# Splitting the chunked-state recurrence into separate update and read-out steps, with PE and VectorE work reordered around it

A Trainium2 kernel in raw Bass, reviewed for correctness before it was run.

## The reference

~~~python
import jax, jax.numpy as jnp
from jax import lax
import numpy as np
D_MODEL = 1024
BATCH = 1
SEQ = 1024
DEPTH = 1
DEC_BATCH = 8
DEC_SEQ = 1
PAST_LEN = 8192
PAGE_SIZE = 128
D_MIX = D_MODEL
C_A = D_MIX // 2
C_B = D_MIX - C_A
HEAD_A = 64
H_A = C_A // HEAD_A
LORA_DECAY = 32
LORA_AAA = 32
LORA_GATE = 96
N_SHIFT = 3 * C_A + LORA_DECAY + LORA_AAA + LORA_GATE
N_IN = N_SHIFT + 2 * C_B
SPLIT_A = (C_A, 2 * C_A, 3 * C_A, 3 * C_A + LORA_DECAY, 3 * C_A + LORA_DECAY + LORA_AAA)
CONV_W = 4
LRU_BLOCKS = 8
LRU_BW = C_B // LRU_BLOCKS
LRU_C = 8.0
N_GROUPS = 4
EXP_PER_GROUP = 4
N_EXPERTS = N_GROUPS * EXP_PER_GROUP
TOP_K = 2
D_EXPERT = 256
ALPHA = (2 * DEPTH) ** 0.25
BETA = (8 * DEPTH) ** -0.25
LN_EPS = 1e-5
GN_EPS = 64e-5
kernel_name = "hymba_rwkv7_rglru_hmoe_deepnorm_step"
def _layer_norm(x, eps=LN_EPS):
    xf = x.astype(jnp.float32)
    mu = jnp.mean(xf, -1, keepdims=True)
    var = jnp.mean(jnp.square(xf - mu), -1, keepdims=True)
    return (xf - mu) * lax.rsqrt(var + eps)
def _token_shift(p, p_prev, mu):
    prev = jnp.concatenate([p_prev[:, None, :], p[:, :-1]], axis=1)
    return p + (prev - p) * mu
def _wkv7_scan(r, decay, k, v, a_vec, b_vec, s0):
    def step(s, inp):
        r_t, w_t, k_t, v_t, a_t, b_t = inp
        sa = jnp.einsum('bhij,bhj->bhi', s, a_t)
        s = s * w_t[:, :, None, :] + sa[..., None] * b_t[:, :, None, :] + v_t[..., None] * k_t[:, :, None, :]
        return s, jnp.einsum('bhij,bhj->bhi', s, r_t)
    xs = tuple(jnp.moveaxis(t, 1, 0) for t in (r, decay, k, v, a_vec, b_vec))
    s_T, ys = lax.scan(step, s0, xs)
    return jnp.moveaxis(ys, 0, 1), s_T
def _rglru_scan(a, u, h0):
    def step(h, inp):
        a_t, u_t = inp
        h = a_t * h + u_t
        return h, h
    h_T, hs = lax.scan(step, h0, (jnp.moveaxis(a, 1, 0), jnp.moveaxis(u, 1, 0)))
    return jnp.moveaxis(hs, 0, 1), h_T
def _causal_conv(x, buf, w, b):
    T = x.shape[1]
    xp = jnp.concatenate([buf.astype(x.dtype), x], axis=1)
    y = b + xp[:, 0:T] * w[0]
    for j in range(1, CONV_W):
        y = y + xp[:, j:j + T] * w[j]
    return y, xp[:, T:]
def _time_mix(h, h_prev, s_wkv, conv_buf, lru_h, p):
    B, T, _ = h.shape
    f32 = jnp.float32
    P = h @ p['w_in']
    p_prev = h_prev.astype(h.dtype) @ p['w_in'][:, :N_SHIFT]
    xs = _token_shift(P[..., :N_SHIFT], p_prev, p['mu_shift'])
    r, k, v, wd, ad, gd = jnp.split(xs, SPLIT_A, axis=-1)
    w_log = -jax.nn.softplus(-(p['w0'] + jnp.tanh(wd) @ p['w_decay_up'])) - 0.5
    decay = jnp.exp(-jnp.exp(w_log.astype(f32)))
    a = jax.nn.sigmoid(p['a0'] + ad @ p['w_a_up'])
    g = jax.nn.sigmoid(gd) @ p['w_g_up']
    def heads(t):
        return t.reshape(B, T, H_A, HEAD_A).astype(f32)
    kk = heads(k * p['k_k'])
    kk = kk / jnp.maximum(jnp.sqrt(jnp.sum(kk * kk, -1, keepdims=True)), 1e-12)
    k = k * (1 + (a - 1) * p['k_a'])
    r_h, k_h, v_h, a_h = heads(r), heads(k), heads(v), heads(a)
    y_a, s_new = _wkv7_scan(r_h, heads(decay), k_h, v_h, -kk, kk * a_h, s_wkv.astype(f32))
    mu = jnp.mean(y_a, -1, keepdims=True)
    var = jnp.mean(jnp.square(y_a - mu), -1, keepdims=True)
    y_a = ((y_a - mu) * lax.rsqrt(var + GN_EPS)).reshape(B, T, C_A) * p['lnx_gain'] + p['lnx_bias']
    bonus = jnp.sum(r_h * k_h * p['r_k'], -1, keepdims=True) * v_h
    y_a = (y_a + bonus.reshape(B, T, C_A)) * g
    gate_b = P[..., N_SHIFT:N_SHIFT + C_B]
    rec_b = P[..., N_SHIFT + C_B:]
    xc, conv_new = _causal_conv(rec_b, conv_buf, p['conv_w'], p['conv_b'])
    xcb = xc.reshape(B, T, LRU_BLOCKS, LRU_BW)
    r_t = jax.nn.sigmoid(jnp.einsum('btnc,ncd->btnd', xcb, p['w_rgate']).reshape(B, T, C_B) + p['b_rgate'])
    i_t = jax.nn.sigmoid(jnp.einsum('btnc,ncd->btnd', xcb, p['w_igate']).reshape(B, T, C_B) + p['b_igate'])
    log_a = -LRU_C * r_t.astype(f32) * jax.nn.softplus(-p['lru_lambda'].astype(f32))
    mult = jnp.sqrt(-jnp.expm1(2.0 * log_a))
    u = mult * (i_t * xc).astype(f32)
    hs, lru_new = _rglru_scan(jnp.exp(log_a), u, lru_h.astype(f32))
    y_b = hs * jax.nn.gelu(gate_b.astype(f32))
    y = jnp.concatenate([y_a, y_b], axis=-1).astype(h.dtype) @ p['w_out']
    return y, s_new, h[:, -1], conv_new, lru_new
def _hier_moe(h, p):
    B, T, D = h.shape
    f32 = jnp.float32
    t = h.reshape(B * T, D)
    gl = (t @ p['w_router_group'] + p['b_router_group']).astype(f32)
    gp = jax.nn.softmax(gl, -1)
    gi = jnp.argmax(gl, -1)
    p_grp = jnp.take_along_axis(gp, gi[:, None], -1)
    el = (t @ p['w_router_expert'] + p['b_router_expert']).astype(f32).reshape(-1, N_GROUPS, EXP_PER_GROUP)
    el = jnp.take_along_axis(el, gi[:, None, None], 1)[:, 0]
    top_v, top_i = lax.top_k(jax.nn.softmax(el, -1), TOP_K)
    top_v = top_v / jnp.sum(top_v, -1, keepdims=True) * p_grp
    eid = gi[:, None] * EXP_PER_GROUP + top_i
    comb = jnp.sum(jax.nn.one_hot(eid, N_EXPERTS, dtype=f32) * top_v[..., None], 1)
    hid = jax.nn.silu(jnp.einsum('nd,edf->nef', t, p['w_exp_gate'])) * jnp.einsum('nd,edf->nef', t, p['w_exp_up'])
    y = jnp.einsum('nef,efd->nd', hid * comb[..., None].astype(hid.dtype), p['w_exp_down'])
    return y.reshape(B, T, D)
def _post_norm(z, gain, bias, dtype):
    return (_layer_norm(z) * gain + bias).astype(dtype)
def _layer(x, c, s_wkv, s_shift, s_conv, s_lru, p):
    mod = jax.nn.silu(c) @ p['w_ada'] + p['b_ada']
    sh1, sc1, g1, sh2, sc2, g2 = jnp.split(mod[:, None, :], 6, axis=-1)
    h = (_layer_norm(x) * (1 + sc1) + sh1).astype(x.dtype)
    y, s_wkv, s_shift, s_conv, s_lru = _time_mix(h, s_shift, s_wkv, s_conv, s_lru, p)
    x = _post_norm(ALPHA * x + (1 + g1) * y, p['ln1_gain'], p['ln1_bias'], x.dtype)
    h = (_layer_norm(x) * (1 + sc2) + sh2).astype(x.dtype)
    x = _post_norm(ALPHA * x + (1 + g2) * _hier_moe(h, p), p['ln2_gain'], p['ln2_bias'], x.dtype)
    return x, s_wkv, s_shift, s_conv, s_lru
def _trunk(x, c, st_wkv, st_shift, st_conv, st_lru, layers):
    wkv, shf, cnv, lru = [], [], [], []
    for l in range(DEPTH):
        x, a, b, d, e = _layer(x, c, st_wkv[l], st_shift[l], st_conv[l], st_lru[l], layers[l])
        wkv.append(a); shf.append(b); cnv.append(d); lru.append(e)
    return x, jnp.stack(wkv), jnp.stack(shf), jnp.stack(cnv), jnp.stack(lru)
def setup_inputs(seed: int = 0) -> dict:
    key = jax.random.key(seed)
    ks = iter(jax.random.split(key, 48))
    f32 = jnp.float32
    def nrm(shape, s):
        return jax.random.normal(next(ks), shape, f32) * s
    Dm = D_MODEL
    u = jax.random.uniform(next(ks), (DEPTH, C_B), f32, 0.9, 0.999)
    base = u ** (1.0 / LRU_C)
    lam = jnp.log(base) - jnp.log1p(-base)
    return {
        'x_prompt': nrm((BATCH, SEQ, Dm), 1.0),
        'x_sample': nrm((DEC_BATCH, DEC_SEQ, Dm), 1.0),
        'c_prompt': nrm((BATCH, Dm), 1.0),
        'c_sample': nrm((DEC_BATCH, Dm), 1.0),
        'state_wkv': nrm((DEPTH, DEC_BATCH, H_A, HEAD_A, HEAD_A), 0.5),
        'state_shift': nrm((DEPTH, DEC_BATCH, Dm), 1.0),
        'state_conv': nrm((DEPTH, DEC_BATCH, CONV_W - 1, C_B), 1.0),
        'state_lru': nrm((DEPTH, DEC_BATCH, C_B), 1.0),
        'w_ada': nrm((DEPTH, Dm, 6 * Dm), 0.1 * Dm ** -0.5),
        'b_ada': nrm((DEPTH, 6 * Dm), 0.01),
        'w_in': nrm((DEPTH, Dm, N_IN), Dm ** -0.5),
        'mu_shift': jax.random.uniform(next(ks), (DEPTH, N_SHIFT), f32),
        'w0': jax.random.uniform(next(ks), (DEPTH, C_A), f32, -5.0, 0.0),
        'w_decay_up': nrm((DEPTH, LORA_DECAY, C_A), 0.1),
        'a0': nrm((DEPTH, C_A), 0.1),
        'w_a_up': nrm((DEPTH, LORA_AAA, C_A), 0.5 * LORA_AAA ** -0.5),
        'w_g_up': nrm((DEPTH, LORA_GATE, C_A), LORA_GATE ** -0.5),
        'k_k': 1.0 + nrm((DEPTH, C_A), 0.1),
        'k_a': 1.0 + nrm((DEPTH, C_A), 0.1),
        'r_k': nrm((DEPTH, H_A, HEAD_A), 0.1),
        'lnx_gain': 1.0 + nrm((DEPTH, C_A), 0.05),
        'lnx_bias': nrm((DEPTH, C_A), 0.01),
        'conv_w': nrm((DEPTH, CONV_W, C_B), CONV_W ** -0.5),
        'conv_b': nrm((DEPTH, C_B), 0.01),
        'w_rgate': nrm((DEPTH, LRU_BLOCKS, LRU_BW, LRU_BW), LRU_BW ** -0.5),
        'b_rgate': nrm((DEPTH, C_B), 0.01),
        'w_igate': nrm((DEPTH, LRU_BLOCKS, LRU_BW, LRU_BW), LRU_BW ** -0.5),
        'b_igate': nrm((DEPTH, C_B), 0.01),
        'lru_lambda': lam,
        'w_out': nrm((DEPTH, D_MIX, Dm), BETA * D_MIX ** -0.5),
        'ln1_gain': 1.0 + nrm((DEPTH, Dm), 0.05),
        'ln1_bias': nrm((DEPTH, Dm), 0.01),
        'w_router_group': nrm((DEPTH, Dm, N_GROUPS), Dm ** -0.5),
        'b_router_group': nrm((DEPTH, N_GROUPS), 0.01),
        'w_router_expert': nrm((DEPTH, Dm, N_EXPERTS), Dm ** -0.5),
        'b_router_expert': nrm((DEPTH, N_EXPERTS), 0.01),
        'w_exp_gate': nrm((DEPTH, N_EXPERTS, Dm, D_EXPERT), Dm ** -0.5),
        'w_exp_up': nrm((DEPTH, N_EXPERTS, Dm, D_EXPERT), Dm ** -0.5),
        'w_exp_down': nrm((DEPTH, N_EXPERTS, D_EXPERT, Dm), BETA * D_EXPERT ** -0.5),
        'ln2_gain': 1.0 + nrm((DEPTH, Dm), 0.05),
        'ln2_bias': nrm((DEPTH, Dm), 0.01),
    }
def reference(x_prompt, x_sample, c_prompt, c_sample, state_wkv, state_shift, state_conv, state_lru,
              w_ada, b_ada, w_in, mu_shift, w0, w_decay_up, a0, w_a_up, w_g_up, k_k, k_a, r_k,
              lnx_gain, lnx_bias, conv_w, conv_b, w_rgate, b_rgate, w_igate, b_igate, lru_lambda,
              w_out, ln1_gain, ln1_bias, w_router_group, b_router_group, w_router_expert,
              b_router_expert, w_exp_gate, w_exp_up, w_exp_down, ln2_gain, ln2_bias):
    layers = [dict(w_ada=w_ada[l], b_ada=b_ada[l], w_in=w_in[l], mu_shift=mu_shift[l], w0=w0[l],
                   w_decay_up=w_decay_up[l], a0=a0[l], w_a_up=w_a_up[l], w_g_up=w_g_up[l],
                   k_k=k_k[l], k_a=k_a[l], r_k=r_k[l], lnx_gain=lnx_gain[l], lnx_bias=lnx_bias[l],
                   conv_w=conv_w[l], conv_b=conv_b[l], w_rgate=w_rgate[l], b_rgate=b_rgate[l],
                   w_igate=w_igate[l], b_igate=b_igate[l], lru_lambda=lru_lambda[l], w_out=w_out[l],
                   ln1_gain=ln1_gain[l], ln1_bias=ln1_bias[l], w_router_group=w_router_group[l],
                   b_router_group=b_router_group[l], w_router_expert=w_router_expert[l],
                   b_router_expert=b_router_expert[l], w_exp_gate=w_exp_gate[l],
                   w_exp_up=w_exp_up[l], w_exp_down=w_exp_down[l], ln2_gain=ln2_gain[l],
                   ln2_bias=ln2_bias[l]) for l in range(DEPTH)]
    bp = x_prompt.shape[0]
    z_wkv = jnp.zeros((DEPTH, bp, H_A, HEAD_A, HEAD_A), jnp.float32)
    z_shift = jnp.zeros((DEPTH, bp, D_MODEL), x_prompt.dtype)
    z_conv = jnp.zeros((DEPTH, bp, CONV_W - 1, C_B), x_prompt.dtype)
    z_lru = jnp.zeros((DEPTH, bp, C_B), jnp.float32)
    y_prompt, wkv_p, shift_p, conv_p, lru_p = _trunk(x_prompt, c_prompt, z_wkv, z_shift, z_conv, z_lru, layers)
    y_sample, wkv_s, shift_s, conv_s, lru_s = _trunk(x_sample, c_sample, state_wkv, state_shift,
                                                     state_conv, state_lru, layers)
    return (y_prompt, y_sample, wkv_p, shift_p, conv_p, lru_p, wkv_s, shift_s, conv_s, lru_s)
_drawn_inputs = setup_inputs
def setup_inputs(seed=0):
    import zlib
    import numpy as np
    out = dict(_drawn_inputs(seed))
    spreads = {}
    factors = {'lnx_gain': 4.399,
     'lnx_bias': 30.898,
     'b_rgate': 24.857,
     'b_igate': 8.0,
     'ln1_bias': 4.086,
     'b_router_group': 6.608,
     'b_router_expert': 21.952,
     'ln2_bias': 5.162}
    for name, (base, spread) in spreads.items():
        noise = np.random.default_rng([zlib.crc32(name.encode()), seed]).standard_normal(out[name].shape)
        drawn = base * np.exp(spread * noise) if base else spread * noise
        out[name] = __import__('jax').numpy.asarray(drawn.astype(out[name].dtype))
    for name, factor in factors.items():
        out[name] = (out[name] * factor).astype(out[name].dtype)
    return out
~~~

## The kernel before

This version passed the check below.

Parts that the change does not touch are left out, as marked.

~~~python
from contextlib import ExitStack
import numpy as np
import concourse.bass as bass
from concourse import mybir
ALU = mybir.AluOpType
ACT = mybir.ActivationFunctionType
F32 = mybir.dt.float32
I32 = mybir.dt.int32
U32 = mybir.dt.uint32
AX_X = mybir.AxisListType.X
P = 128
D_MODEL = 1024
KC = D_MODEL // P
SEQ = 1024
DEC = 8
NTOK = SEQ + DEC
NCOL = NTOK + DEC
NJ = 4
HEAD = 64
CHUNK = 64
HALF = 512
GRP = 256
PAD = 3
NEXP = 16
DEXP = 256
ALPHA = 2 ** 0.25
DECAY = float(np.exp(-0.5))
LN_EPS = 1e-5
GN_EPS = 64e-5
COLS = [(0, 348), (348, 348), (696, 344)]
NMOD = 2048
COLT = 32
NCT = 4
STEPS = 20
NTILE = NCT * STEPS
FIRST = [int(STEPS * c / (NTOK * 2 / NEXP / COLT + 0.5)) for c in range(NCT)]
TILES = [(i * P, P) for i in range(SEQ // P)] + [(SEQ, DEC)]
ORDER = (0, 1, 2, 3, 4, 5, 6, 8, 7)
SPOT = 7
LAST = tuple(range(9))
(MU_R, MU_K, MU_V, W0, A0, K_K, K_A, R_K, LNX_G, LNX_B, CW0, CW1, CW2, CW3, C_BIAS, B_RG, B_IG,
 LAM) = range(18)
NPRM = 18
ARENA = 53200
class Signal:
    def __init__(self, ctx, nc, name):
        self.sem = ctx.enter_context(nc.semaphore(name))
# ... lines 48 to 51 left out
def build(nc, x_all, c_t, shift_t, wkv0, conv0, lru0, state_conv, w_ada, b_ada, w_in, w_lo, prm, mu_lo,
          w_a_up, w_gw_up, w_rg, w_ig, w_out, ln_rows, w_rt, b_rt, w_gu, w_dn,
          y_all, wkvp_o, wkvs_o, shift_o, conv_o, convs_o, lru_o):
    lane_scr = nc.dram_tensor("lane_scr", (64, 1024), F32, kind="Internal").ap()
    q_scr = nc.dram_tensor("q_scr", (6, 32, P), F32, kind="Internal").ap()
    y_scr = nc.dram_tensor("y_scr", (32, P), F32, kind="Internal").ap()
    mod_scr = nc.dram_tensor("mod_scr", (4, 9, D_MODEL), F32, kind="Internal").ap()
    h2_scr = nc.dram_tensor("h2_scr", (NTOK, D_MODEL), F32, kind="Internal").ap()
    slot_scr = nc.dram_tensor("slot_scr", (STEPS * P, D_MODEL), F32, kind="Internal").ap()
    with ExitStack() as ctx:
        def sb(name, shape, stack=ctx):
            return stack.enter_context(nc.sbuf_tensor(name, shape, F32))
        def sem(name):
            return ctx.enter_context(nc.semaphore(name))
        ps = ctx.enter_context(nc.psum_tensor("ps", [P, 8, 512], F32))
        arena = ctx.enter_context(nc.sbuf_tensor("arena", [P, ARENA], F32))
# ... lines 68 to 102 left out
        S = v3(take(2 * HEAD), 2)
# ... lines 104 to 164 left out
        SAMP = {}
# ... lines 166 to 240 left out
        GB = 5888
# ... lines 242 to 283 left out
        PLACES = [[(c, slice(CHUNK * (c ^ a), CHUNK * (c ^ a) + CHUNK)) for c in range(2)] for a in range(2)]
# ... lines 285 to 340 left out
        SN = NJ * DEC
# ... lines 342 to 383 left out
        V, A, T, G = nc.vector, nc.scalar, nc.tensor, nc.gpsimd
        HV = {**h, **g_, **samp}
        YG = [(ld_yg[0], 0), (ld_yg[1], 0), (ld_xg[0], 16 * STEPS // 2), (ld_xg[1], 16 * STEPS // 2),
              (HV["s_stored"], 16), (HV["s_ystored"], 16), (HV["s_yrow"], 16), (row_stored, 16 * 8), (HV["s_rows"], 16 * 7)]
        HT_DVE, HT_ACT = (0, 1, 3, 4, 6), (2, 5, 7)
# ... lines 389 to 653 left out
        def _(pe):
# ... lines 655 to 684 left out
            def project_chunk(n, c, lhs, rows, amid=None):
# ... lines 686 to 692 left out
                for k in range(KC):
                    if k == KC // 2 and amid:
                        amid(c)
                    mm = T.matmul(ps[0:rows, c, 0:w], lhs(k), hT[:, k, c0:c0 + w],
                                  start=(k == 0), stop=(k == KC - 1))
                mm.then_inc(win_mm, 1)
# ... lines 699 to 716 left out
            for c in range(3):
                c0, w = COLS[c]
                pe.wait_ge(win_out, c + 1)
                for m in range(2):
                    for g in range(4):
                        k = 2 * g + m
                        mm = T.matmul(ps[32 * g:32 * g + 32, c, 0:w], wlo[:, k, 128:160], hT[:, k, c0:c0 + w],
                                      start=(m == 0), stop=(m == 1))
                mm.then_inc(win_mm, 1)
                pe.wait_ge(ld_ada[(3 + c) % 2], 16 * ((3 + c) // 2 + 1))
                mod_mms(3 + c, ada[(3 + c) % 2])
            for c in range(3):
                c0, w = COLS[c]
                pe.wait_ge(win_out, 3 + c + 1)
                T.matmul(ps[0:32, 3 + c, 0:w], fold_lo, pad4[:, PAD + c0:PAD + c0 + w], start=True,
                         stop=True).then_inc(ad_mm, 1)
            pe.wait_ge(ld_const, 16 * 9)
            pe.wait_ge(ld_samp, 16 * 4)
            for j in range(NJ):
# ... lines 736 to 805 left out
                for hf in range(2):
                    it = 2 * j + hf
                    t0 = PAD + hf * HALF
                    AR0, AR1, bb, k2, Bh, Kh, eP, rkp = kept[hf]
                    AR = ARs[hf]
                    def heads():
                        for a in range(2):
                            for hh in range(2):
                                yield hh, a, slice(HEAD * hh, HEAD * hh + HEAD)
                    def stage(g, name, waits, products, last=True):
                        gi = 2 * it + g
                        for w in waits:
                            pe.wait_ge(HV[w], gi + 1)
                        for out, lhs, rhs in products:
                            mm = T.matmul(out, lhs, rhs, start=True, stop=True)
                        if last:
                            mm.then_inc(HV[name], 1)
                    def zunit(g, b):
                        return grp[g].bank(b)[:, 0:256].rearrange("p (w h t) -> p w h t", w=2, h=2)
                    def chunks():
                        for hh in range(2):
# ... lines 827 to 830 left out
                    def toks(g, a):
                        return slice(grp[g].c0 + P * a, grp[g].c0 + P * a + P)
                    def grams(m, n, g, src):
                        q = grp[g]
                        for hh, a, r in heads():
                            mm = T.matmul(q.bank(2 * n + hh)[:, 256 * a:256 * a + 256], src[r, toks(g, a)],
# ... lines 837 to 842 left out
                    else:
                        pe.wait_ge(HV["y_roots"], 2 * it)
                        grams(1, 0, 1, bb)
                        pe.wait_ge(HV["half_done"], it)
                    grams(hf, 1, 1, k2)
                    def turn(m, g):
                        q = grp[g]
                        AR0_, Bh_, Kh_ = kept[m][0], kept[m][4], kept[m][5]
                        v0 = PAD + m * HALF + q.c0
                        pe.wait_ge(HV["ak_out"], 4 * j + 2 * m + g + 1)
                        for a in range(2):
# ... lines 854 to 864 left out
                    for g in range(2):
                        q = grp[g]
                        stage(g, "akv_mm", ("tok_out",),
                              [(q.bank(2 + a)[at_, r], q.ak[t_, hh, a, 0, t_], q.vtok[t_, a, r])
                               for hh, a, r, t_, at_ in chunks()])
                    pe.wait_ge(p_in, 80 * (j + 1))
                    for g in range(2):
                        q = grp[g]
                        stage(g, "u_mm", ("dt_out", "akv_out"),
                              [(zunit(g, a)[t_, :, hh], pinv(hf, g)[at_, hh, a, at_], q.z[at_, :, a, hh])
                               for hh, a, r, t_, at_ in chunks()])
                    for g in range(2):
                        q = grp[g]
                        stage(g, "w_mm", ("u_out",),
                              [(zunit(g, 2 + a)[at_, :, hh], q.dtg[t_, hh, a, 0, t_], q.u[t_, :, a, hh])
                               for hh, a, r, t_, at_ in chunks()])
                    for g in range(2):
                        q = grp[g]
                        stage(g, "z_mm", ("w_out",),
                              [(zunit(g, a)[t_, :, hh], pinv(hf, g)[at_, hh, a, at_], q.z[at_, :, a, hh])
                               for hh, a, r, t_, at_ in chunks()])
                    for g in range(2):
                        q = grp[g]
                        stage(g, "rt_mm", ("z_out",),
                              [(q.bank(0)[r, P * a:P * a + P], q.z[:, 0, a, hh, :], q.dtg[:, hh, a, 1, :])
                               for hh, a, r in heads()] +
                              [(q.bank(2 + c)[r, HEAD * a:HEAD * a + HEAD], q.zt[HEAD * c:HEAD * c + HEAD, 0, a, r],
                                q.btok[HEAD * c:HEAD * c + HEAD, a, r]) for hh, a, r in heads() for c in range(2)], False)
                        for a in range(2):
                            for last, left, right in ((False, q.btok, q.zt[:, 1]), (True, q.ktok, q.vtok)):
                                for hh in range(2):
                                    r = slice(HEAD * hh, HEAD * hh + HEAD)
                                    for c in range(2):
                                        t_ = slice(HEAD * c, HEAD * c + HEAD)
                                        mm = T.matmul(q.bank(2 + c)[r, 128 + HEAD * a:128 + HEAD * a + HEAD],
                                                      left[t_, a, r], right[t_, a, r], start=not last, stop=last,
                                                      skip_group_check=True)
                        mm.then_inc(HV["rt_mm"], 1)
                    def y_products(g):
                        q = grp[g]
                        for hh, a, r in heads():
                            T.matmul(q.bank(1)[r, P * a:P * a + P], q.z[:, 1, a, hh, :], q.dtg[:, hh, a, 1, :],
                                     start=(a == 0), stop=False, skip_group_check=True)
                        for hh, a, r in heads():
                            T.matmul(q.bank(1)[r, P * a:P * a + P], q.vtok[:, a, r], q.ak[:, hh, a, 1, :],
                                     start=False, stop=False, skip_group_check=True)
                    def state_step(g, n):
                        q = grp[g]
                        gi = 2 * it + g
                        if n == 0:
                            pe.wait_ge(HV["tt_out"], gi + 1)
                            pe.wait_ge(HV["rh_out"], gi + 1)
                        cur = 4 * gi + n
                        if cur % 16 == 0:
                            pe.wait_ge(s_zero, j + 1)
                        if cur:
                            pe.wait_ge(state_out, cur)
                        out = q.bank(0)[:, 256 + HEAD * (n % 2):256 + HEAD * (n % 2) + HEAD]
                        for hh in range(2):
                            r = slice(HEAD * hh, HEAD * hh + HEAD)
                            mm = T.matmul(out[r], q.tt[r, n, :], S[r, n % 2, :], start=True, stop=True)
                        mm.then_inc(state_mm, 1)
                        for hh in range(2):
                            r = slice(HEAD * hh, HEAD * hh + HEAD)
                            mm = T.matmul(q.bank(1)[r, HEAD * n:HEAD * n + HEAD], S[r, n % 2, :], q.rh[r, HEAD * n:HEAD * n + HEAD],
                                     start=False, stop=(n == 3), skip_group_check=True)
                        if n == 3:
                            mm.then_inc(HV["y_mm"], 1)
                    y_products(0)
                    state_step(0, 0)
                    y_products(1)
                    for n in range(1, 4):
                        state_step(0, n)
                    state_step(1, 0)
                    pe.wait_ge(HV["y_out"], 2 * it + 1)
                    if hf == 0:
                        grams(1, 0, 0, kept[1][2])
                    elif j < NJ - 1:
                        keys_chunk(j + 1, 0)
                    state_step(1, 1)
                    state_step(1, 2)
                    if hf == 0:
                        grams(1, 1, 0, kept[1][3])
                    state_step(1, 3)
                    T.matmul(bank[6], g_up[:, js], pgd[:, t0:t0 + HALF], start=True, stop=True)
                    pe.wait_ge(HV["y_out"], 2 * it + 2)
                    pe.wait_ge(state_out, 8 * (it + 1))
                    T.matmul(bank[4], blk_mean, Y, start=True, stop=True).then_inc(HV["y_turns"], 1)
                    if hf and j < NJ - 1:
                        keys_chunk(j + 1, 1)
                    pe.wait_ge(HV["y_roots"], 2 * it + 1)
                    for n in range(4):
                        mm = T.matmul(bank[5][:, 2 * n:2 * n + 2], tmp[:, P * n:P * n + P], one_head(blk_mean),
                                      start=True, stop=True)
                    mm.then_inc(HV["y_turns"], 1)
                    if hf == 0:
                        turn(1, 0)
                    if hf and j < NJ - 1:
                        keys_chunk(j + 1, 2)
                    pe.wait_ge(HV["y_sums"], 2 * it + 2)
                    for n in range(4):
                        for hh in range(2):
                            mm = T.matmul(bank[7][HEAD * hh:HEAD * hh + HEAD, P * n:P * n + P],
                                          gnorm[:, 2 * n + hh:2 * n + hh + 1].to_broadcast([P, HEAD]), ident,
                                          start=True, stop=True)
                    mm.then_inc(HV["y_turns"], 1)
            pe.wait_ge(HV["half_done"], 2 * NJ)
            for b_, lhs, rhs in ((4, w_up, pwd), (5, a_up, pad_), (6, g_up, pgd)):
                for j in range(NJ):
                    mm = T.matmul(bank[b_][:, DEC * j:DEC * j + DEC], lhs[:, P * j:P * j + P],
                                  rhs[:, PAD + SEQ:PAD + NTOK], start=True, stop=True)
            mm.then_inc(SAMP["s_up"][0], 1)
            pe.wait_ge(*SAMP["s_sq"])
            T.matmul(bank[3][:, 0:SN], blk_ones, s_t.rearrange("p j b -> p (j b)"), start=True,
                     stop=True).then_inc(SAMP["s_norm"][0], 1)
            for a, w_ in ((0, rg), (1, ig)):
                for j in range(NJ):
                    mm = T.matmul(bank[7][:, SN * a + DEC * j:SN * a + DEC * j + DEC], w_[:, j, :], s_xc[:, j, :],
                                  start=True, stop=True)
            mm.then_inc(SAMP["s_gates"][0], 1)
            def out_half(i, n):
# ... lines 986 to 1157 left out
        def _(act):
# ... lines 1159 to 1184 left out
            for c_ in (slice(0, COLS[0][1]), slice(COLS[0][1], SEQ)):
                for k in HT_ACT:
                    last = A.activation(hT[:, k, c_], hT[:, k, c_], ACT.Identity, bias=modT[:, k, 0:1],
                                        scale=modT[:, 8 + k, 0:1])
                last.then_inc(ht_act, 1)
            act.wait_ge(ld_const, 16 * 9)
            link(A.activation(der[:, D_TMP, :], par[:, LAM, :], ACT.Abs))
            link(A.activation(der[:, D_TMP, :], der[:, D_TMP, :], ACT.Exp, scale=-1.0))
            A.activation(der[:, D_TMP, :], der[:, D_TMP, :], ACT.Ln, bias=ones[:, 0:1]).then_inc(par_tanh, 1)
            def chunk_out(n, c, dst, gate=None):
                c0, w = COLS[c]
                act.wait_ge(win_mm, 3 * n + c + 1)
                if gate is None:
                    A.activation(dst[:, PAD + c0:PAD + c0 + w], ps[0:dst.shape[0], c, 0:w], ACT.Copy).then_inc(win_out, 1)
                else:
                    if c == 2:
                        A.activation(pgs[:, gate, :], ps[:, c, SEQ - c0:NTOK - c0], ACT.Copy)
                    w = min(w, SEQ - c0)
                    A.activation(yT[:, NJ + gate, c0:c0 + w], ps[:, c, 0:w], ACT.Gelu_apprx_tanh).then_inc(win_out, 1)
            def project_out(n, dst, beside=None, gate=None):
                for c in range(3):
# ... lines 1206 to 1214 left out
            for c in range(3):
                c0, w = COLS[c]
                act.wait_ge(ad_mm, c + 1)
                A.activation(pad_[:, PAD + c0:PAD + c0 + w], ps[0:32, 3 + c, 0:w], ACT.Copy).then_inc(ad_out, 1)
            act.wait_ge(lora_shifted, 1)
            A.activation(pwd[:, PAD:PAD + NTOK], pwd[:, PAD:PAD + NTOK], ACT.Tanh).then_inc(lora_tanh, 1)
            A.activation(pgd[:, PAD:PAD + NTOK], pgd[:, PAD:PAD + NTOK], ACT.Tanh, scale=0.5).then_inc(lora_tanh, 1)
            act.wait_ge(params_ready, 1)
            for j in range(NJ):
# ... lines 1224 to 1269 left out
                for hf in range(2):
                    it = 2 * j + hf
                    eP = kept[hf][6]
                    def out(g, name, wait, dst, src):
                        act.wait_ge(HV[wait], 2 * it + g + 1)
                        A.activation(dst, src, ACT.Copy).then_inc(HV[name], 1)
                    for g in range(2):
                        q = grp[g]
                        act.wait_ge(HV["turned"], 2 * it + g + 1)
                        A.activation(q.vb, q.bank(3), ACT.Copy)
                        A.activation(q.kflat, q.bank(2)[:, 256:512], ACT.Copy)
# ... lines 1281 to 1288 left out
                    for g in range(2):
                        q = grp[g]
                        act.wait_ge(HV["y_mm"], 2 * it + g + 1)
                        A.activation(Y[:, q.c0:q.c0 + GRP], q.bank(1)[:, 0:GRP], ACT.Copy).then_inc(HV["y_out"], 1)
                        if g == 0 and hf and j < NJ - 1:
                            act.wait_ge(HV["prep_done"], j + 1)
                            chunk_out(7 + 5 * j, 0, pk)
                    act.wait_ge(HV["y_sums"], 2 * it + 1)
                    A.activation(tmp, Y, ACT.Square).then_inc(HV["y_roots"], 1)
                    if hf and j < NJ - 1:
                        chunk_out(7 + 5 * j, 1, pk)
                    act.wait_ge(HV["y_turns"], 3 * it + 2)
                    A.activation(gnorm, ps[:, 5, 0:8], ACT.Sqrt, bias=eps[:, 1:2]).then_inc(HV["y_roots"], 1)
                    if hf and j < NJ - 1:
# ... lines 1303 to 1326 left out
            def h2t_copy(i):
                rt = TILES[ORDER[i]][1]
                act.wait_ge(h2_turned, 2 * i + 1)
                for n in range(2):
                    last = A.activation(h2t[:, 4 * n:4 * n + 4, 0:rt],
                                        ps[:, 4 + n, :].rearrange("p (k t) -> p k t", k=4)[:, :, 0:rt], ACT.Copy)
                last.then_inc(h2t_out, 1)
            def parts_copy(i):
                rt = TILES[ORDER[i]][1]
# ... lines 1336 to 1397 left out
            for t in LAST:
                for a in range(2):
                    last = A.activation(wdiag[t][:, P * a:P * a + P], ident, ACT.Identity, scale=rt_s[5 + a][:, t:t + 1])
                last.then_inc(y_first, 1)
            for i, t in enumerate(LAST):
                rt = TILES[t][1]
# ... lines 1404 to 1414 left out
        def _(dve):
# ... lines 1416 to 1426 left out
            TT, TS, STT = V.tensor_tensor, V.tensor_scalar, V.scalar_tensor_tensor
# ... lines 1428 to 1468 left out
            for c_ in (slice(0, COLS[0][1]), slice(COLS[0][1], SEQ)):
                for k in HT_DVE:
                    last = TS(hT[:, k, c_], hT[:, k, c_], modT[:, 8 + k, 0:1], modT[:, k, 0:1], ALU.mult, ALU.add)
                if c_.start == 0:
                    last.then_inc(ht_dve, 1)
            hs_ = hT[:, :, SEQ:NTOK]
            link(TT(hs_, hs_, modT[:, 8:16, 1:9], ALU.mult))
# ... lines 1476 to 1502 left out
            for j in range(NJ):
                def shift_tile(q, b_, mu, d0=tmp, d1=Y):
# ... lines 1505 to 1508 left out
                    for o, n, before_, d_ in parts:
                        dst = psm[:, q, j, :] if n == DEC else b_[:, o:o + n]
                        last = STT(out=dst, in0=d_, scalar=pcol(mu, j), in1=b_[:, o:o + n], op0=ALU.mult, op1=ALU.add)
                        if n == DEC:
                            return last
                        lag(last)
                def chunks(ap):
                    return ap.rearrange("p (c t) -> p c t", t=CHUNK)
# ... lines 1517 to 1521 left out
                halves = [(2 * j + n + 1, slice(PAD + n * HALF, PAD + (n + 1) * HALF), *prep_bufs[n], *kept[n])
                          for n in range(2)]
                for n1, cols, sq, lam, cum, eN, aa, kk, AR0, AR1, bb, k2, Bh, Kh, eP, rkp in halves:
                    dve.wait_ge(HV["ta_ready"], n1)
                    lag(TS(lam, lam, -0.5 * DECAY, -0.5 * DECAY, ALU.mult, ALU.add))
                for n1, cols, sq, lam, cum, eN, aa, kk, AR0, AR1, bb, k2, Bh, Kh, eP, rkp in halves:
                    lag(V.tensor_tensor_scan(cum, reset, lam, 0.0, ALU.mult, ALU.add))
                for n1, cols, sq, lam, cum, eN, aa, kk, AR0, AR1, bb, k2, Bh, Kh, eP, rkp in halves:
                    lag(TS(aa, aa, 0.5, 0.5, ALU.mult, ALU.add))
                for n1, cols, sq, lam, cum, eN, aa, kk, AR0, AR1, bb, k2, Bh, Kh, eP, rkp in halves:
                    TT(lam, cum, lam, ALU.subtract).then_inc(HV["cum_ready"], 1)
                dve.wait_ge(HV["nrm_ready"], j + 1)
                link(TS(knorm, knorm, 1e-12, None, ALU.max))
                V.reciprocal(knorm, knorm).then_inc(HV["kinv_ready"], 1)
                for n1, cols, sq, lam, cum, eN, aa, kk, AR0, AR1, bb, k2, Bh, Kh, eP, rkp in halves:
                    lag(TS(sq, aa, pcol(K_A, j), dcol(D_OKA, j), ALU.mult, ALU.add))
                for n1, cols, sq, lam, cum, eN, aa, kk, AR0, AR1, bb, k2, Bh, Kh, eP, rkp in halves:
                    lag(TT(k2, pk[:, cols], sq, ALU.mult))
                dve.wait_ge(HV["k_turns"], 2 * j + 2)
                for n1, cols, sq, lam, cum, eN, aa, kk, AR0, AR1, bb, k2, Bh, Kh, eP, rkp in halves:
                    lag(STT(out=kk, in0=pk[:, cols], scalar=pcol(K_K, j), in1=ps[:, 4 + 2 * ((n1 - 1) % 2), :],
                            op0=ALU.mult, op1=ALU.mult))
                for n1, cols, sq, lam, cum, eN, aa, kk, AR0, AR1, bb, k2, Bh, Kh, eP, rkp in halves:
                    lag(TT(bb, kk, aa, ALU.mult))
                for n1, cols, sq, lam, cum, eN, aa, kk, AR0, AR1, bb, k2, Bh, Kh, eP, rkp in halves:
                    dve.wait_ge(HV["exp_ready"], n1)
                    lag(STT(out=AR0, in0=kk, scalar=-1.0, in1=lam, op0=ALU.mult, op1=ALU.mult))
                for n1, cols, sq, lam, cum, eN, aa, kk, AR0, AR1, bb, k2, Bh, Kh, eP, rkp in halves:
                    chain_v.on(TT(bb, bb, eN, ALU.mult))
                    dve.wait_ge(chain_v.sem, chain_v.n - (n1 % 2))
                V.memset(rs, 0.0).then_inc(HV["bb_ready"], 1)
                for n1, cols, sq, lam, cum, eN, aa, kk, AR0, AR1, bb, k2, Bh, Kh, eP, rkp in halves:
                    lag(TT(chunks(Bh), chunks(bb), ends(eP), ALU.mult))
                dve.wait_ge(win_out, 6 + 15 * j + 6)
                link(shift_tile(1, pr, MU_R))
                for n1, cols, sq, lam, cum, eN, aa, kk, AR0, AR1, bb, k2, Bh, Kh, eP, rkp in halves:
                    STT(out=rkp, in0=pr[:, cols], scalar=pcol(R_K, j), in1=k2, op0=ALU.mult,
                        op1=ALU.mult).then_inc(HV["rkp_ready"], 1)
                for n1, cols, sq, lam, cum, eN, aa, kk, AR0, AR1, bb, k2, Bh, Kh, eP, rkp in halves:
                    lag(TT(AR1, pr[:, cols], eP, ALU.mult))
                for n1, cols, sq, lam, cum, eN, aa, kk, AR0, AR1, bb, k2, Bh, Kh, eP, rkp in halves:
                    lag(TT(k2, k2, eN, ALU.mult))
                for n1, cols, sq, lam, cum, eN, aa, kk, AR0, AR1, bb, k2, Bh, Kh, eP, rkp in halves:
                    lag(TT(chunks(Kh), chunks(k2), ends(eP), ALU.mult))
                dve.wait_ge(win_out, 6 + 15 * j + 9)
# ... lines 1567 to 1583 left out
                for k in range(1, 31):
                    w = 31 - k
                    prod = lane_tmp[:, 0:k * w].rearrange("l (s t) -> l s t", t=w)
                    link(TT(prod, m[:, 0:k, k:k + 1].to_broadcast([64, k, w]),
                            m[:, k:k + 1, k + 1:32].to_broadcast([64, k, w]), ALU.mult))
                    last = TT(m[:, 0:k, k + 1:32], m[:, 0:k, k + 1:32], prod, ALU.add)
                    if k < 30:
                        link(last)
                last.then_inc(HV["solved"], 1)
                dve.wait_ge(win_out, 6 + 15 * j + 12)
                link(shift_tile(2, pv, MU_V, gbuf[0], gbuf[1]))
                def banks2(g, b_, w):
                    return ps[:, 4 * g + b_:4 * g + b_ + 2, 0:w]
                def strict_b(gi):
                    q = grp[gi % 2]
                    dve.wait_ge(HV["gram_b"], gi + 1)
                    TT(q.dtg.rearrange("p h a w t -> p (h a) (w t)"),
                       banks2(gi % 2, 0, 512).rearrange("p b (a x) -> p (b a) x", a=2),
                       mask_dt.rearrange("p w t -> p (w t)").unsqueeze(1).to_broadcast([P, 4, 256]),
                       ALU.mult).then_inc(HV["dt_out"], 1)
                def strict_k(gi):
                    q = grp[gi % 2]
                    dve.wait_ge(HV["gram_k"], gi + 1)
                    TT(q.ak.rearrange("p h a w t -> p (h a) (w t)"),
                       banks2(gi % 2, 2, 512).rearrange("p b (a x) -> p (b a) x", a=2),
                       mask_ak.rearrange("p w t -> p (w t)").unsqueeze(1).to_broadcast([P, 4, 256]),
                       ALU.mult).then_inc(HV["ak_out"], 1)
# ... lines 1611 to 1617 left out
                last_done()
                for xc, tr, ti, t2, hs in lru_bufs:
                    last = STT(out=t2, in0=hs, scalar=1.0, in1=t2, op0=ALU.add, op1=ALU.mult)
                    last.then_inc(HV["q_ready"], 1)
                dve.wait_ge(HV["q_ready"], 2 * j + 2)
                strict_b(4 * j)
                strict_b(4 * j + 1)
                strict_k(4 * j)
                strict_k(4 * j + 1)
                for xc, tr, ti, t2, hs in lru_bufs:
                    lag(TS(ti, ti, 0.5, 0.5, ALU.mult, ALU.add))
                for xc, tr, ti, t2, hs in lru_bufs:
                    lag(TT(ti, ti, xc, ALU.mult))
                for n, (xc, tr, ti, t2, hs) in enumerate(lru_bufs):
                    dve.wait_ge(HV["lru_mult"], 2 * j + n + 1)
                    lag(TT(ti, ti, t2, ALU.mult))
                last_done()
                for n, (xc, tr, ti, t2, hs) in enumerate(lru_bufs):
                    start = lru_bufs[0][2][:, HALF - 1:HALF] if n else 0.0
                    link(V.tensor_tensor_scan(ti, tr, ti, start, ALU.mult, ALU.add))
                V.tensor_copy(lru_last[:, j, 0:1], lru_bufs[1][2][:, HALF - 1:HALF])
                dve.wait_ge(win_out, 6 + 15 * j + 15)
                for n, (xc, tr, ti, t2, hs) in enumerate(lru_bufs):
                    y_ = yT[:, NJ + j, HALF * n:HALF * n + HALF]
                    last = TT(y_, ti, y_, ALU.mult)
                done(last, HV["prep_done"], j + 1)
                for hf in range(2):
                    it = 2 * j + hf
                    n1 = it + 1
                    AR0, AR1, bb, k2, Bh, Kh, eP, rkp = kept[hf]
                    if hf:
                        strict_b(2 * it + 1)
                        strict_k(2 * it + 1)
                    for g in range(2):
                        dve.wait_ge(HV["w_mm"], 2 * it + g + 1)
                        TT(grp[g].z_pairs, grp[g].z_pairs, solution(g, 2), ALU.add).then_inc(HV["w_out"], 1)
                    def transitions(g):
                        q = grp[g]
                        gi = 2 * it + g + 1
                        dve.wait_ge(HV["rt_mm"], gi)
                        TT(q.rh, AR1[:, q.c0:q.c0 + GRP], q.bank(0)[:, 0:GRP], ALU.add).then_inc(HV["rh_out"], 1)
                        for n in range(4):
                            end = q.c0 + CHUNK * n + CHUNK - 1
                            last = STT(out=q.tt[:, n, :], in0=ident_h, scalar=eP[:, end:end + 1],
                                       in1=q.bank(2 + n % 2)[:, HEAD * (n // 2):HEAD * (n // 2) + HEAD], op0=ALU.mult, op1=ALU.add)
                        link(V.tensor_copy(into[:, g, :].rearrange("p (a c v) -> p c a v", a=2, c=2),
                                           banks2(g, 2, 256)[:, :, 128:256].rearrange("p c (a v) -> p c a v", a=2)))
                        last.then_inc(HV["tt_out"], 1)
                    def next_state(g, n):
                        dve.wait_ge(state_mm, 4 * (2 * it + g) + n + 1)
                        TT(S[:, (n + 1) % 2, :], grp[g].bank(0)[:, 256 + HEAD * (n % 2):256 + HEAD * (n % 2) + HEAD],
                           into[:, g, HEAD * n:HEAD * n + HEAD], ALU.add).then_inc(state_out, 1)
                    transitions(0)
                    next_state(0, 0)
                    transitions(1)
                    for n in range(1, 4):
                        next_state(0, n)
                    next_state(1, 0)
                    if hf == 0:
                        strict_b(2 * it + 2)
                    next_state(1, 1)
                    next_state(1, 2)
                    if hf == 0:
                        strict_k(2 * it + 2)
                    next_state(1, 3)
                    dve.wait_ge(HV["y_turns"], 3 * it + 1)
                    TT(Y, Y, ps[:, 4, :], ALU.subtract).then_inc(HV["y_sums"], 1)
                    if hf:
                        dve.wait_ge(state_out, 8 * (it + 1))
                        lag(V.tensor_copy(sfin[:, j, :], S[:, 0, :]))
                    dve.wait_ge(HV["y_roots"], 2 * it + 2)
                    V.reciprocal(gnorm, gnorm).then_inc(HV["y_sums"], 1)
                    parts = [slice(GRP * g, GRP * g + GRP) for g in range(2)]
                    dve.wait_ge(HV["y_turns"], 3 * it + 3)
                    for c_ in parts:
                        lag(TT(Y[:, c_], Y[:, c_], ps[:, 7, c_], ALU.mult))
                    for c_ in parts:
                        lag(TS(Y[:, c_], Y[:, c_], pcol(LNX_G, j), pcol(LNX_B, j), ALU.mult, ALU.add))
                    for c_ in parts:
                        lag(TT(Y[:, c_], Y[:, c_], rkp[:, c_], ALU.add))
                    last_done()
                    done(TT(yT[:, j, HALF * hf:HALF * hf + HALF], Y, ps[:, 6, :], ALU.mult), HV["half_done"], n1)
            def pb(q):
                return par[:, q, :].unsqueeze(2).to_broadcast([P, NJ, DEC])
            dve.wait_ge(ld_samp, 16 * 6)
            link(TT(s_xc, s_conv[:, :, 0, :], pb(CW0), ALU.mult))
            for m in (1, 2, 3):
                link(TT(s_kk, s_conv[:, :, m, :] if m < 3 else pxs, pb(CW0 + m), ALU.mult))
                link(TT(s_xc, s_xc, s_kk, ALU.add))
            done(TT(s_xc, s_xc, pb(C_BIAS), ALU.add), *SAMP["s_conv"])
            k_, r_, v_ = psm[:, 0], psm[:, 1], psm[:, 2]
            link(TT(s_kk, k_, pb(K_K), ALU.mult))
            done(TT(s_t, s_kk, s_kk, ALU.mult), *SAMP["s_sq"])
            dve.wait_ge(*SAMP["s_wa"])
            link(TS(s_lam, s_lam, -0.5 * DECAY, -0.5 * DECAY, ALU.mult, ALU.add))
            done(TS(s_a, s_a, 0.5, 0.5, ALU.mult, ALU.add), *SAMP["s_lam"])
            dve.wait_ge(*SAMP["s_nrm"])
            link(TS(s_t, s_t, 1e-12, None, ALU.max))
            link(V.reciprocal(s_t, s_t))
            link(TT(s_kk, s_kk, s_t, ALU.mult))
            link(TT(s_t, s_a, pb(K_A), ALU.mult))
# ... lines 1719 to 1756 left out
            def state_written():
                link(TT(s_T, vrow(s_vr), krow(2), ALU.mult))
                link(TT(s_S, s_S, s_T, ALU.add))
            def state_read():
                link(TT(s_T, s_S, krow(0), ALU.mult))
                done(V.tensor_reduce(s_yr, s_T, AX_X, ALU.add), *SAMP["s_y"])
# ... lines 1763 to 1787 left out
            for i in range(9):
                t, rt = ORDER[i], TILES[ORDER[i]][1]
                for at_, part in ((1, state_against), (2, state_removed), (3, state_written), (4, state_read),
                                  (5, sample_moments), (6, sample_out)):
                    if i == at_:
# ... lines 1793 to 1952 left out
            for i, t in enumerate(LAST):
# ... lines 1954 to 1960 left out
                for c_ in parts:
                    last = STT(out=z_[:, c_], in0=x1[0:rt, t, c_], scalar=ALPHA, in1=z_[:, c_], op0=ALU.mult, op1=ALU.add)
                    if c_ is parts[0]:
                        lag(last)
                last.then_inc(var_ready, 1)
                if i:
                    scales(i - 1)
# ... lines 1968 to 1972 left out
def kernel(x_prompt, x_sample, c_prompt, c_sample, state_wkv, state_shift, state_conv, state_lru,
# ... lines 1974 to 2028 left out
    for name, a in d.items():
        a = np.ascontiguousarray(a)
        arrays[f"in_{name}"] = a
        args[name] = nc.dram_tensor(f"in_{name}", a.shape, mybir.dt.from_np(a.dtype), kind="ExternalInput").ap()
    for name, shape in outs.items():
        args[name] = nc.dram_tensor(f"out_{name}", shape, F32, kind="ExternalOutput").ap()
# ... lines 2035 to 2048 left out
~~~

## The change

The state recurrence is a serial PE–VectorE chain, and the old code put each chunk's output read-out, the `rh` addition and the whole `y_products` block on that chain. The change splits the PE work into `y_solved`, `y_values`, `state_step` and `state_read`, so that output products fill the gaps while VectorE forms the next state. On VectorE, `transitions` is split into `transitions`, `entering` and `reads`. The first state update can then start once `tt` is ready, and `rh` is awaited only by the read-out that consumes it.

~~~diff
--- before.py
+++ after.py
@@ -899,22 +899,23 @@
                                         mm = T.matmul(q.bank(2 + c)[r, 128 + HEAD * a:128 + HEAD * a + HEAD],
                                                       left[t_, a, r], right[t_, a, r], start=not last, stop=last,
                                                       skip_group_check=True)
                         mm.then_inc(HV["rt_mm"], 1)
-                    def y_products(g):
+                    def y_solved(g):
                         q = grp[g]
                         for hh, a, r in heads():
                             T.matmul(q.bank(1)[r, P * a:P * a + P], q.z[:, 1, a, hh, :], q.dtg[:, hh, a, 1, :],
                                      start=(a == 0), stop=False, skip_group_check=True)
+                    def y_values(g):
+                        q = grp[g]
                         for hh, a, r in heads():
                             T.matmul(q.bank(1)[r, P * a:P * a + P], q.vtok[:, a, r], q.ak[:, hh, a, 1, :],
                                      start=False, stop=False, skip_group_check=True)
                     def state_step(g, n):
                         q = grp[g]
                         gi = 2 * it + g
                         if n == 0:
                             pe.wait_ge(HV["tt_out"], gi + 1)
-                            pe.wait_ge(HV["rh_out"], gi + 1)
                         cur = 4 * gi + n
                         if cur % 16 == 0:
                             pe.wait_ge(s_zero, j + 1)
                         if cur:
@@ -923,30 +924,45 @@
                         for hh in range(2):
                             r = slice(HEAD * hh, HEAD * hh + HEAD)
                             mm = T.matmul(out[r], q.tt[r, n, :], S[r, n % 2, :], start=True, stop=True)
                         mm.then_inc(state_mm, 1)
+                    def state_read(g, n):
+                        q = grp[g]
+                        if n == 0:
+                            pe.wait_ge(HV["rh_out"], 2 * it + g + 1)
                         for hh in range(2):
                             r = slice(HEAD * hh, HEAD * hh + HEAD)
                             mm = T.matmul(q.bank(1)[r, HEAD * n:HEAD * n + HEAD], S[r, n % 2, :], q.rh[r, HEAD * n:HEAD * n + HEAD],
                                      start=False, stop=(n == 3), skip_group_check=True)
                         if n == 3:
                             mm.then_inc(HV["y_mm"], 1)
-                    y_products(0)
+                    y_solved(0)
                     state_step(0, 0)
-                    y_products(1)
-                    for n in range(1, 4):
-                        state_step(0, n)
+                    y_values(0)
+                    state_read(0, 0)
+                    state_step(0, 1)
+                    y_solved(1)
+                    state_read(0, 1)
+                    state_step(0, 2)
+                    y_values(1)
+                    state_read(0, 2)
+                    state_step(0, 3)
+                    state_read(0, 3)
                     state_step(1, 0)
+                    state_read(1, 0)
                     pe.wait_ge(HV["y_out"], 2 * it + 1)
                     if hf == 0:
                         grams(1, 0, 0, kept[1][2])
                     elif j < NJ - 1:
                         keys_chunk(j + 1, 0)
                     state_step(1, 1)
+                    state_read(1, 1)
                     state_step(1, 2)
+                    state_read(1, 2)
                     if hf == 0:
                         grams(1, 1, 0, kept[1][3])
                     state_step(1, 3)
+                    state_read(1, 3)
                     T.matmul(bank[6], g_up[:, js], pgd[:, t0:t0 + HALF], start=True, stop=True)
                     pe.wait_ge(HV["y_out"], 2 * it + 2)
                     pe.wait_ge(state_out, 8 * (it + 1))
                     T.matmul(bank[4], blk_mean, Y, start=True, stop=True).then_inc(HV["y_turns"], 1)
@@ -1650,37 +1666,45 @@
                         strict_k(2 * it + 1)
                     for g in range(2):
                         dve.wait_ge(HV["w_mm"], 2 * it + g + 1)
                         TT(grp[g].z_pairs, grp[g].z_pairs, solution(g, 2), ALU.add).then_inc(HV["w_out"], 1)
+                    def reads(g):
+                        q = grp[g]
+                        dve.wait_ge(HV["rt_mm"], 2 * it + g + 1)
+                        TT(q.rh, AR1[:, q.c0:q.c0 + GRP], q.bank(0)[:, 0:GRP], ALU.add).then_inc(HV["rh_out"], 1)
                     def transitions(g):
                         q = grp[g]
-                        gi = 2 * it + g + 1
-                        dve.wait_ge(HV["rt_mm"], gi)
-                        TT(q.rh, AR1[:, q.c0:q.c0 + GRP], q.bank(0)[:, 0:GRP], ALU.add).then_inc(HV["rh_out"], 1)
+                        dve.wait_ge(HV["rt_mm"], 2 * it + g + 1)
                         for n in range(4):
                             end = q.c0 + CHUNK * n + CHUNK - 1
                             last = STT(out=q.tt[:, n, :], in0=ident_h, scalar=eP[:, end:end + 1],
                                        in1=q.bank(2 + n % 2)[:, HEAD * (n // 2):HEAD * (n // 2) + HEAD], op0=ALU.mult, op1=ALU.add)
+                        last.then_inc(HV["tt_out"], 1)
+                    def entering(g):
                         link(V.tensor_copy(into[:, g, :].rearrange("p (a c v) -> p c a v", a=2, c=2),
                                            banks2(g, 2, 256)[:, :, 128:256].rearrange("p c (a v) -> p c a v", a=2)))
-                        last.then_inc(HV["tt_out"], 1)
                     def next_state(g, n):
                         dve.wait_ge(state_mm, 4 * (2 * it + g) + n + 1)
                         TT(S[:, (n + 1) % 2, :], grp[g].bank(0)[:, 256 + HEAD * (n % 2):256 + HEAD * (n % 2) + HEAD],
                            into[:, g, HEAD * n:HEAD * n + HEAD], ALU.add).then_inc(state_out, 1)
                     transitions(0)
+                    entering(0)
+                    reads(0)
                     next_state(0, 0)
+                    reads(1)
+                    next_state(0, 1)
                     transitions(1)
-                    for n in range(1, 4):
-                        next_state(0, n)
+                    next_state(0, 2)
+                    entering(1)
+                    next_state(0, 3)
                     next_state(1, 0)
+                    next_state(1, 1)
                     if hf == 0:
                         strict_b(2 * it + 2)
-                    next_state(1, 1)
                     next_state(1, 2)
+                    next_state(1, 3)
                     if hf == 0:
                         strict_k(2 * it + 2)
-                    next_state(1, 3)
                     dve.wait_ge(HV["y_turns"], 3 * it + 1)
                     TT(Y, Y, ps[:, 4, :], ALU.subtract).then_inc(HV["y_sums"], 1)
                     if hf:
                         dve.wait_ge(state_out, 8 * (it + 1))
~~~

## The check

The check is the build for the chip, then a run in the instruction-level simulator with its race detector on. The run must end, and the outputs must be finite and agree with the reference within bounds. The ways it can end:

A. it passes
B. a data race: two accesses to the same memory (SBUF, PSUM or DRAM) that nothing orders, a PSUM bank conflict among them
C. a semaphore race: a wait that different increments can meet, or an increment or clear that is not ordered with a wait and can change what the wait sees
D. deadlock or hang: instructions wait on each other for ever, whether the build finds the cycle, the simulator stops, or the run times out
E. NaN or inf turns up in an output or on the way
F. wrong values: finite, but they differ from the reference by more than the check allows
G. a read of memory that was never written or still holds another tile's data, or an access out of bounds
H. the build refuses the kernel: no space, an operand or instruction that the hardware rules do not allow, or a check of the builder such as low-precision accumulation
I. the chip stops the program with an error

## The review, before the run

**Least trusted: bank 0 of group 0 at the start of every half.** `grp[g].bank(b)` is `ps[:, 4*g+b]`, as `banks2` shows. The `rt_mm` stage leaves the `rh` term in `q.bank(0)[:, 0:256]`. `state_step` writes `q.bank(0)[:, 256 + HEAD * (n % 2):...]`, which is the same 2 KiB bank, in both 64-partition halves and so in all four quadrants.

The old `state_step(0, 0)` waited on both `tt_out` and `rh_out`, so VectorE's read of columns 0:256 had finished before PE wrote columns 256:320. The new one waits only on `tt_out`; the `rh_out` wait has moved into `state_read`.

On VectorE the order for group 0 is `transitions(0)`, `entering(0)`, `reads(0)`. `tt_out` is raised by the last STT of `transitions(0)`, two instructions before `reads(0)` touches bank 0.

For it=0:
- PE needs `tt_out>=1` and `s_zero>=1`, then writes `ps[:, 0, 256:320]`.
- VectorE, after raising `tt_out` to 1, copies into `into` and then reads `ps[:, 0, 0:256]`.
- Apart from `rt_mm`, VectorE's next wait on PE is `state_mm` in `next_state(0, 0)`, after `reads(0)`. PE's wait on `rh_out` comes after the write.

Neither side orders the other. For it>=1 the extra `state_out >= 8*it` wait covers only the previous half.

The byte ranges are disjoint. The Trainium skill's PSUM page, however, says a PE write and a VectorE read on one bank and quadrant collide even at different columns, and must be guarded by bank. In likely timing VectorE finishes early, because PE still has group 1's `rt_mm` stage and `y_solved(0)` to run. That is luck, not a semaphore, and an ordering-based detector at bank granularity would report it. A byte-granular or purely timed detector would not.

**Group 1, bank 0.** `reads(1)` precedes `transitions(1)`. `state_step(1, 0)` waits for `tt_out >= 2*it+2`, raised after `reads(1)`, and for four more `state_out`, the last three of them raised after `reads(1)`. Safe.

**Banks 2 and 3.** `entering(0)` and `entering(1)` precede `next_state(0, 0)` and `next_state(0, 3)`. PE rewrites these banks (`grams(1, 1, 0, ...)`, `bank[6]`) only after later `state_out` waits. Safe.

**Bank 1 accumulation.** `y_solved` opens with `start=(a == 0)` per partition half. `y_values` and `state_read` follow with `start=False`, in PE order. The interleaved `y_solved(1)` is in the other group's bank. `y_mm` is still raised by read 3. Safe.

**State double buffer `S`.** `next_state(n)` overwrites the slot read by step and read n-1. It waits for `state_mm` of step n, and every `state_read(n-1)` precedes `state_step(n)` on PE. Reads of S[n%2] follow the step's `state_out` wait. Safe.

**`into`.** The copy is under `link`, so it completes before `next_state` uses it. `into[:, 1]` is ready before `next_state(1, 0)`. Safe.

**`q.tt`, `q.rh` reuse.** The next half writes them only after a later `rt_mm`, which follows all earlier PE reads. Safe.

**`q.dtg`, `q.ak` reuse.** `strict_b(2 * it + 2)` and `strict_k` wait on grams that PE issues after `y_solved(0)` and `y_values(0)`. Safe.

**Counts.** Per half: `tt_out` 2, `rh_out` 2, `state_mm` 8, `state_out` 8. The waits use `2*it+g+1`, `4*(2*it+g)+n+1` and `cur`, in increment order. No semaphore gains a second producer.

**Deadlock.** Moving `strict_b` behind `next_state(1, 1)` is harmless: step (1,1) follows the gram on PE, and step (1,2) needs only `next_state(1, 1)`. `strict_k` after `next_state(1, 3)` still precedes `turn(1, 0)`'s `ak_out` need. `state_read(0, 0)` needs `reads(0)`, which waits only on `rt_mm`. No cycle.

**Numerics, shapes.** Operands and sizes are unchanged. Within bank 1 the summation order is unchanged too.

The one suspicion not closed by a line of code is bank 0 of group 0.

A 0.28, B 0.62, C 0.02, D 0.02, E 0.01, F 0.02, G 0.01, H 0.01, I 0.01

Forecast: B.

## The result

The version failed with a data race.

~~~text
PsumBankConflict: PSUM bank conflict (core 0): DVE READ(ps) and the earlier PE WRITE(ps) both use PSUM bank 0, partitions 0-31, and nothing orders them: the earlier instruction is PE instruction #568 and engine DVE is only synchronized with PE instructions through #535. Two engines may not access one 2048-byte PSUM bank within the same 32-partition quadrant at the same time, reads included and whether or not their bytes overlap (here partitions 0-63 on PE and 0-127 on DVE): the bank is one single-ported RAM per partition and the hardware does not arbitrate. On trn2 the NEFF runs to completion and NRT reports TRAINIUM_NC_ERROR_TYPE_PSUM_COLLISION (NRT_EXEC_COMPLETED_WITH_ERR, code 1004), a colliding read can return corrupted data and a colliding Activation or DVE write is mostly dropped; measured for every pairing of a PE write, an Activation read or write and a DVE read or write in one block, clean across quadrants and across banks. Order the two with a semaphore wait, or put them on different banks. (neuron-cc's scheduler fences such pairs, in a pass concourse does not run; Tile serializes the accesses to each PSUM bank.)
Prior Instruction I-7256 :  PE Matmult wait:S[s_zero]>=1 out=[dt.float32@ps_set+256:[[4096, 64], [1, 64]]] in=[dt.float32@arena_set+18418:[[53200, 64], [1, 64]], dt.float32@arena_set+47924:[[53200, 64], [1, 64]]] start_tensor_calc=True stop_tensor_calc=True tile_size=(64, 64) tile_position=(0, 0) 
Current Instruction I-13100 : DVE TensorTensor wait:S[rt_mm]>=1 out=[dt.float32@arena_set+48180:[[53200, 128], [1, 256]]] in=[dt.float32@arena_set+33076:[[53200, 128], [1, 256]], dt.float32@ps_set:[[4096, 128], [1, 256]]] op=AluOpType.add  update:S[rh_out]++1
~~~

## The repair

A later version passed the same check. Against the failing version:

~~~diff
--- before.py
+++ after.py
@@ -909,32 +909,31 @@
                         q = grp[g]
                         for hh, a, r in heads():
                             T.matmul(q.bank(1)[r, P * a:P * a + P], q.vtok[:, a, r], q.ak[:, hh, a, 1, :],
                                      start=False, stop=False, skip_group_check=True)
                     def state_step(g, n):
                         q = grp[g]
                         gi = 2 * it + g
                         if n == 0:
                             pe.wait_ge(HV["tt_out"], gi + 1)
+                            pe.wait_ge(HV["rh_out"], gi + 1)
                         cur = 4 * gi + n
                         if cur % 16 == 0:
                             pe.wait_ge(s_zero, j + 1)
                         if cur:
                             pe.wait_ge(state_out, cur)
                         out = q.bank(0)[:, 256 + HEAD * (n % 2):256 + HEAD * (n % 2) + HEAD]
                         for hh in range(2):
                             r = slice(HEAD * hh, HEAD * hh + HEAD)
                             mm = T.matmul(out[r], q.tt[r, n, :], S[r, n % 2, :], start=True, stop=True)
                         mm.then_inc(state_mm, 1)
                     def state_read(g, n):
                         q = grp[g]
-                        if n == 0:
-                            pe.wait_ge(HV["rh_out"], 2 * it + g + 1)
                         for hh in range(2):
                             r = slice(HEAD * hh, HEAD * hh + HEAD)
                             mm = T.matmul(q.bank(1)[r, HEAD * n:HEAD * n + HEAD], S[r, n % 2, :], q.rh[r, HEAD * n:HEAD * n + HEAD],
                                      start=False, stop=(n == 3), skip_group_check=True)
                         if n == 3:
                             mm.then_inc(HV["y_mm"], 1)
                     y_solved(0)
                     state_step(0, 0)
                     y_values(0)
@@ -1680,21 +1679,21 @@
                                        in1=q.bank(2 + n % 2)[:, HEAD * (n // 2):HEAD * (n // 2) + HEAD], op0=ALU.mult, op1=ALU.add)
                         last.then_inc(HV["tt_out"], 1)
                     def entering(g):
                         link(V.tensor_copy(into[:, g, :].rearrange("p (a c v) -> p c a v", a=2, c=2),
                                            banks2(g, 2, 256)[:, :, 128:256].rearrange("p c (a v) -> p c a v", a=2)))
                     def next_state(g, n):
                         dve.wait_ge(state_mm, 4 * (2 * it + g) + n + 1)
                         TT(S[:, (n + 1) % 2, :], grp[g].bank(0)[:, 256 + HEAD * (n % 2):256 + HEAD * (n % 2) + HEAD],
                            into[:, g, HEAD * n:HEAD * n + HEAD], ALU.add).then_inc(state_out, 1)
+                    reads(0)
                     transitions(0)
                     entering(0)
-                    reads(0)
                     next_state(0, 0)
                     reads(1)
                     next_state(0, 1)
                     transitions(1)
                     next_state(0, 2)
                     entering(1)
                     next_state(0, 3)
                     next_state(1, 0)
                     next_state(1, 1)
~~~

## Which parts matter

Each of these was run through the same check:

- only the part of the repair at lines 918 to 918 (from `cur = 4 * gi + n`) of the failing version: passed the check
- only the part of the repair at lines 930 to 931 (from `if n == 0:`) of the failing version: failed with a data race, as before
- only the part of the repair at lines 1689 to 1691 (from `transitions(0)`) of the failing version: passed the check

## Why

**The fault.** `rh` and the new state share a PSUM bank. The `rt_mm` stage leaves the `rh` term in `q.bank(0)[:, 0:256]`, which `reads` consumes with `TT(q.rh, AR1[:, q.c0:q.c0 + GRP], q.bank(0)[:, 0:GRP], ALU.add)`. `state_step` writes `q.bank(0)[:, 256 + HEAD * (n % 2):...]`: other columns of the same 2 KiB bank, on the same partitions.

Before the change, `state_step` at n == 0 waited for `rh_out`, so PE wrote only after that read. The change did two things that together removed the order:
- it moved `pe.wait_ge(HV["rh_out"], ...)` into `state_read`, after the matmul that writes bank 0;
- it placed `reads(0)` after `transitions(0)` and `entering(0)`, so `tt_out`, the wait that remained, is raised before the read.

**Reaching the message.** The matmul carries `wait:S[s_zero]>=1` and `ps_set+256` on 64 partitions. `s_zero` is awaited at `cur % 16 == 0` with value `j + 1`, so j = 0, and there `cur` can only be 0. This is `state_step(0, 0)` at it = 0, its hh = 0 matmul. The DVE instruction waits `rt_mm>=1`, which is `reads(0)` at it = 0.

The numbers agree, if waits are not numbered. VectorE knows PE up to the increment of `rt_mm` by group 0, #535. Group 1's `rt_mm` stage has 4 + 8 + 16 = 28 matmuls and `y_solved(0)` has 4, which reaches #567. The next matmul is #568. None of those 32 waits for `tt_out`, so no wait on VectorE keeps PE from having them done before VectorE reaches `reads(0)`. Once `tt_out` rises, PE may write while VectorE is still in `entering(0)`, which is under `link`, or at `reads(0)`.

**The repair.** The runs of parts show two independent cures.
- The restored `rh_out` wait in `state_step` passes alone: the bank is written only after the read has completed.
- Moving `reads(0)` ahead of `transitions(0)` passes alone: `tt_out` is then raised by a later VectorE instruction than the read, so the wait PE already has covers it. Group 1 had this order in the failing version, with `reads(1)` before `transitions(1)`.

Both order the two accesses by a semaphore, so they cure the fault. Deleting the wait in `state_read` cures nothing: alone it fails as before. With the wait in `state_step`, which precedes `state_read` on PE, it is a redundant line removed.

**Not settled.** The report names one pair, in the first half. The same lines run in later halves, with only waits on the previous half's `state_out` added; no report for those is shown. Moving `reads(0)` while deleting the wait in `state_read`, with no wait added in `state_step`, was not run. The cost of either cure in time is not shown.

## On a chip

Yes, it could do harm: the Trainium skill's PSUM page says that a TensorE write and a VectorE read on one bank and quadrant at once raise `PSUM_COLLISION`, with status 1004 and mostly wrong read data, even at disjoint columns. Here the wrong data would enter `q.rh` and so the outputs. Whether the two would overlap in time on a chip is not shown by any run above.

## The review in hindsight

The review forecast B and named the exact pair. The deciding step was to ask what still ordered PE's write to bank 0 against VectorE's read once the wait had moved. It answered with code order on both engines: "`tt_out` is raised by the last STT of `transitions(0)`, two instructions before `reads(0)` touches bank 0." It also saw that disjoint columns do not help.

One side remark is weak: "In likely timing VectorE finishes early, because PE still has group 1's `rt_mm` stage and `y_solved(0)` to run." Neither of those waits for `tt_out`, so no wait on VectorE holds PE back from them while VectorE runs `transitions(0)` and `entering(0)`. The tool in fact lists the PE write as the earlier of the two. The review did not rest on it: it called that timing luck, not a semaphore, and the doubt it stated was whether the detector works by order and by bank.

Its finding that group 1 was safe because `reads(1)` precedes `transitions(1)` matches the reordering that the repair gave group 0.

## What to carry to other kernels

When a wait is moved later to shorten a serial chain, list everything it ordered, not only the buffer it is named for: `rh_out` guarded `q.rh` and also PE's next write to bank 0. Check PSUM between two engines by bank and 32-partition quadrant, since their accesses to disjoint columns of one bank and quadrant still conflict when nothing orders them. When an engine's instructions are reordered, check which reads come after the increment the other engine waits for; a read placed after that increment is not ordered by it, and for one placed before, check that the increment sits on an instruction that cannot complete before the read has.
